# A change to a kernel

A Trainium2 kernel in Tile for eight cores. Each change is traced through the code before it is run; then its result is given, and at the end why.

## The inputs

From the reference program:

~~~python
D_MODEL = 1024
BATCH = 1
SEQ = 1024
DEPTH = 2
GRID_W = 64
CTX_LEN = 256
EPS = 1e-6
POOL_WINDOWS = (2, 4, 8, 16)
POOL_GROUP = D_MODEL // 16
POOL_WIDTH = len(POOL_WINDOWS) * POOL_GROUP
DIFF_HEAD_DIM = 64
DIFF_V_DIM = 2 * DIFF_HEAD_DIM
DIFF_HEADS = (D_MODEL - POOL_WIDTH) // DIFF_V_DIM
DIFF_WIDTH = DIFF_HEADS * DIFF_V_DIM
QK_WIDTH = DIFF_HEADS * 2 * DIFF_HEAD_DIM
EVEN_IN_WIDTH = POOL_WIDTH + 2 * QK_WIDTH + DIFF_WIDTH
SPLIT_IDX = [POOL_WIDTH, POOL_WIDTH + QK_WIDTH, POOL_WIDTH + 2 * QK_WIDTH]
KV_START = POOL_WIDTH + QK_WIDTH
Q_BLOCK = 128
ROPE_THETA = 10000.0
ROPE_AXIS_PAIRS = DIFF_HEAD_DIM // 4
CHUNK = 128
SG_WIDTH = 2 * D_MODEL
SG_GROUPS = 8
SG_GROUP_DIM = SG_WIDTH // SG_GROUPS
FFN_HIDDEN = 4 * D_MODEL
kernel_name = 'hybrid_pool_diffattn_sgmlp_prefix_dit'
_first_inputs = setup_float32
_narrow_inputs = setup_float32
~~~

The reference program's inputs, by name, type and shape, before any split over the cores:

~~~text
x: bfloat16 [1, 1024, 1024]
c: bfloat16 [1, 1024]
ctx: bfloat16 [1, 256, 1024]
c_ctx: bfloat16 [1024]
ada_w: bfloat16 [2, 1024, 6144]
ada_b: bfloat16 [2, 6144]
norm_mix_g: bfloat16 [2, 1024]
norm_ffn_g: bfloat16 [2, 1024]
ffn_w1: bfloat16 [2, 1024, 4096]
ffn_w2: bfloat16 [2, 4096, 1024]
ev_w_in: bfloat16 [1, 1024, 2560]
ev_w_out: bfloat16 [1, 1024, 1024]
pool_w: bfloat16 [1, 4, 64, 64]
pool_scale: bfloat16 [1, 256]
q_norm_g: bfloat16 [1, 64]
k_norm_g: bfloat16 [1, 64]
lam_q1: bfloat16 [1, 64]
lam_k1: bfloat16 [1, 64]
lam_q2: bfloat16 [1, 64]
lam_k2: bfloat16 [1, 64]
sub_norm_g: bfloat16 [1, 128]
od_w_in: bfloat16 [1, 1024, 4096]
sg_ln_g: bfloat16 [1, 2048]
sg_ln_b: bfloat16 [1, 2048]
sg_w: bfloat16 [1, 8, 128, 128]
sg_b: bfloat16 [1, 8, 128]
od_w_out: bfloat16 [1, 2048, 1024]
~~~

## The kernel

This version passes the check below.

~~~python
import math
import ml_dtypes
import numpy as np
import concourse.bass as bass
from concourse import mybir
from concourse.libnrt import PhysicalAddress, get_dma_mask_from_physical, logical_to_physical_core_id
F32 = mybir.dt.float32
BF = mybir.dt.bfloat16
HF = mybir.dt.float16
AF = mybir.ActivationFunctionType
ALU = mybir.AluOpType
AX = mybir.AxisListType
ALL = ("core_a", "core_b", "hbm")
D = 1024
NTOK = 1024
EPS = 1e-6
NH = 6
WINDOWS = (2, 4, 8, 16)
LAM_INIT = 0.8 - 0.6 * math.exp(0.0)
def input_shard_spec():
    return {
        "x": (None, ALL, None),
        "ctx": (None, ALL, None),
        "ffn_w1": (None, None, "hbm"),
        "ffn_w2": (None, "hbm", None),
        "ada_w": (None, None, ALL),
        "ada_b": (None, ALL),
    }
def _rope_tables():
    t = np.arange(NTOK)
    rows = (t // 64).astype(np.float32)
    cols = (t % 64).astype(np.float32)
    inv = (10000.0 ** (-np.arange(16, dtype=np.float32) / 16)).astype(np.float32)
    ang = np.concatenate([rows[:, None] * inv, cols[:, None] * inv], axis=-1)
    cos, sin = np.cos(ang), np.sin(ang)
    c = np.repeat(cos, 2, axis=1)
    s = np.stack([-sin, sin], axis=-1).reshape(NTOK, 64)
    return np.concatenate([c, s], axis=1).astype(np.float32)
def _pool_tables():
    main = np.zeros((8, 128, 4, 128), np.float32)
    halo = np.zeros((8, 128, 4, 128), np.float32)
    for r in range(8):
        for gi, w in enumerate(WINDOWS):
            for tl in range(128):
                t = r * 128 + tl
                lo, hi = max(t - w // 2, 0), min(t + w // 2, NTOK)
                for s in range(lo, hi):
                    v = 1.0 / (hi - lo)
                    sl = s - r * 128
                    if 0 <= sl < 128:
                        main[r, sl, gi, tl] += v
                    elif sl < 0:
                        halo[r, 64 + (r - 1) * 8 + sl + 8, gi, tl] += v
                    else:
                        halo[r, (r + 1) * 8 + sl - 128, gi, tl] += v
                main[r, tl, gi, tl] -= 1.0
    return main.reshape(8 * 128, 512), halo.reshape(8 * 128, 512)
def kernel(tc, ins, outs):
    nc = tc.nc
    out = outs[0]
    V, S, PE, G, SP = nc.vector, nc.scalar, nc.tensor, nc.gpsimd, nc.sync
    rope_d = nc.inline_tensor(_rope_tables(), name="rope_tab")
    pm, ph = _pool_tables()
    poolm_d = nc.inline_tensor(pm.astype(ml_dtypes.bfloat16), name="pool_main_tab")
    poolh_d = nc.inline_tensor(ph.astype(ml_dtypes.bfloat16), name="pool_halo_tab")
    id_d = nc.inline_tensor(np.eye(128).astype(ml_dtypes.bfloat16), name="ident_tab")
    seln = np.zeros((96, 2), np.float32)
    for p in range(96):
        if p % 32 < 4:
            seln[p, p % 2] = 1.0
    sel_d = nc.inline_tensor(seln.astype(np.float16), name="sel_tab")
    from contextlib import ExitStack
    with ExitStack() as st:
        common = st.enter_context(tc.sbuf_pool(name="common", bufs=1))
        ring = st.enter_context(tc.sbuf_pool(name="ring", bufs=9))
        work = st.enter_context(tc.sbuf_pool(name="work", bufs=2))
        attst = ExitStack()
        att = attst.enter_context(tc.sbuf_pool(name="att", bufs=1))
        awork = attst.enter_context(tc.sbuf_pool(name="awork", bufs=2))
        psS = st.enter_context(tc.psum_pool(name="psS", bufs=2))
        psT = st.enter_context(tc.psum_pool(name="psT", bufs=2))
        def big():
            return psS.tile([128, 1536], F32, name="pbig", tag="S")
        def small(dt=F32):
            return psT.tile([128, 512 if dt == F32 else 1024], dt, name="psmall", tag="t")
        S.preload_act_table_set("natural_log_exp_and_others")
        csb = common.tile([128, 2, 8], BF, name="csb")
        SP.dma_start(out=csb[:, 0, :], in_=ins["c"][0, :].rearrange("(p k) -> p k", p=128))
        S.dma_start(out=csb[:, 1, :], in_=ins["c_ctx"][:].rearrange("(p k) -> p k", p=128))
        sel = common.tile([96, 2], HF, name="sel")
        S.dma_start(out=sel[:], in_=sel_d[:, :])
        a0 = common.tile([128, 8, 768], BF, name="ada", tag="ada")
        av = ins["ada_w"][0].rearrange("(p k) n -> p k n", k=8)
        for q in range(4):
            SP.dma_start(out=a0[:, 2 * q:2 * q + 2, :], in_=av[:, 2 * q:2 * q + 2, :])
        xb = att.tile([128, D], BF, name="xb")
        SP.dma_start(out=xb[:], in_=ins["x"][0])
        xe = att.tile([32, D], BF, name="xe")
        SP.dma_start(out=xe[:], in_=ins["ctx"][0])
        NR = 48
        R_NM, R_NF, R_AB, R_SUB, R_PS = 0, 16, 32, 44, 45
        prow = att.tile([NR, 128], BF, name="prow")
        V.memset(prow[:], 0.0)
        ident = common.tile([128, 128], BF, name="ident")
        S.dma_start(out=ident[:], in_=id_d[:, :])
        S.dma_start(out=prow[R_AB:R_AB + 12, :], in_=ins["ada_b"][:, :].rearrange("l (k p) -> (l k) p", p=128))
        S.dma_start(out=prow[R_NM:R_NM + 16, :], in_=ins["norm_mix_g"][:, :].rearrange("l (k p) -> (l k) p", p=128))
        G.dma_start(out=prow[R_NF:R_NF + 16, :], in_=ins["norm_ffn_g"][:, :].rearrange("l (k p) -> (l k) p", p=128))
        G.dma_start(out=prow[R_SUB:R_SUB + 1, :], in_=ins["sub_norm_g"][:, :])
        G.dma_start(out=prow[R_PS:R_PS + 2, :], in_=ins["pool_scale"][:, :].rearrange("l (k p) -> (l k) p", p=128))
        identh = common.tile([128, 128], HF, name="identh")
        V.tensor_copy(out=identh[:], in_=ident[:])
        def ring_tile(n, gate, shape):
            t = ring.tile(shape, BF, name="wchunk", tag="w")
            return t
        def behind(dma, trigger):
            if trigger is not None:
                tc.add_manual_dep(dma.ins, trigger.ins.name,
                                  mybir.DependencyInfo(mybir.DependencyClass.Sync, mybir.DependencyReason.DATA),
                                  reason="exchange first")
        def load_cols(ap2d, c0, n=512, gate=None):
            t = ring_tile(n, gate, [128, 8, n])
            behind(SP.dma_start(out=t[:], in_=ap2d.rearrange("(k p) n -> p k n", p=128)[:, :, c0:c0 + n]), gate)
            return t
        def load_rows(ap2d, r0, gate=None):
            t = ring_tile(1024, gate, [128, 4, 1024])
            behind(SP.dma_start(out=t[:], in_=ap2d[r0:r0 + 512, :].rearrange("(k p) n -> p k n", p=128)), gate)
            return t
        w_in = ins["ev_w_in"][0]
        wi = {2: load_cols(w_in, 1024)}
        pid = S.partition_id()
        rope = att.tile([128, 128], F32, name="rope")
        gq = att.tile([128, 2, 64], BF, name="gq")
        poolm = att.tile([128, 4, 128], BF, name="poolm")
        poolh = att.tile([128, 4, 128], BF, name="poolh")
        eps = common.tile([128, 1], F32, name="eps")
        V.memset(eps[:], EPS)
        half = common.tile([128, 1], F32, name="half")
        V.memset(half[:], -0.5)
        ones = common.tile([128, 128], BF, name="ones")
        V.memset(ones[:], 1.0)
        onef = common.tile([1, 128], F32, name="onef")
        V.memset(onef[:], 1.0)
        def rsqrt(dst, src, scale):
            S.activation(out=dst, in_=src, func=AF.Ln, scale=scale, bias=eps[:dst.shape[0], :])
            S.activation(out=dst, in_=dst, func=AF.Exp, scale=-0.5)
        ctmp = common.tile([128, 16], F32, name="ctmp")
        cs = common.tile([128, 8, 32], BF, name="cs")
        V.memset(cs[:], 0.0)
        csf = common.tile([128, 2, 8], F32, name="csf")
        cflat = csb[:].rearrange("p a b -> p (a b)")
        V.tensor_scalar(out=ctmp[:], in0=cflat, scalar1=-1.0, scalar2=80.0, op0=ALU.mult, op1=ALU.min)
        S.activation(out=ctmp[:], in_=ctmp[:], func=AF.Exp)
        V.tensor_scalar_add(out=ctmp[:], in0=ctmp[:], scalar1=1.0)
        V.reciprocal(out=ctmp[:], in_=ctmp[:])
        V.tensor_mul(out=csf[:].rearrange("p a b -> p (a b)"), in0=ctmp[:], in1=cflat)
        csk = csf[:].rearrange("p b k -> p k b")
        V.tensor_copy(out=cs[:, :, 0:2], in_=csk)
        V.tensor_tensor(out=cs[:, :, 2:4], in0=csk, in1=cs[:, :, 0:2], op=ALU.subtract)
        pv = common.tile([128, NR], F32, name="pv")
        tp = small(BF)
        PE.transpose(out=tp[:, 0:NR], in_=prow[:], identity=ident[0:NR, 0:NR])
        V.tensor_copy(out=pv[:], in_=tp[:, 0:NR])
        modall = [common.tile([128, 8, 12], F32, name="modall0")]
        kT_all = att.tile([128, 8, 768], HF, name="kT_all")
        kc_all = att.tile([128, 8, 192], HF, name="kc_all")
        v_all = att.tile([128, 8, 768], BF, name="v_all")
        vc_all = [att.tile([128, 768], BF, name=f"vc{i}") for i in range(2)]
        uh_all = att.tile([128, 256], BF, name="uh_all")
        cc = attst.enter_context(tc.collective(
            replica_groups=[list(range(8))],
            shared_outs=[modall[0][:], kT_all[:], kc_all[:], v_all[:], vc_all[0][:], vc_all[1][:], uh_all[:]],
            sems=11))
        def bcast(i, dst, src, pat="R p f -> S p R f"):
            inc = cc.remote_dma_broadcast_einops(dst, src, remote_sem=cc.sems[i], repeat=pat, local_sem=cc.sems[10])
            cc.wait_inc(cc.sems[i], inc, acquire=[dst])
            sent.append(src)
            return cc.last_trigger
        sent = []
        def ada_gemv(l, aw, ncol):
            ps = big()
            for k in range(8):
                g = k % 3
                for hf in range(2):
                    PE.matmul(ps[32 * g:32 * g + 32, 512 * hf:512 * hf + 384], lhsT=cs[:, k, :],
                              rhs=aw[:, k, 384 * hf:384 * hf + 384], start=(k < 3), stop=(k >= 5))
            rows = work.tile([96, 768], HF, name="adarow", tag="adarow", bufs=1)
            S.copy(out=rows[:, 0:384], in_=ps[0:96, 0:384])
            V.tensor_copy(out=rows[:, 384:768], in_=ps[0:96, 512:896])
            p2 = small()
            for j in range(6):
                PE.matmul(p2[:, j * ncol:(j + 1) * ncol], lhsT=rows[:, j * 128:(j + 1) * 128],
                          rhs=sel[:, 0:ncol], start=True, stop=True)
            mm = common.tile([128, 6, ncol], F32, name=f"modm{l}")
            b = pv[:, R_AB + 6 * l:R_AB + 6 * l + 6]
            V.tensor_tensor(out=mm[:], in0=p2[:, 0:6 * ncol].rearrange("p (a b) -> p a b", b=ncol),
                            in1=b.unsqueeze(2).to_broadcast([128, 6, ncol]), op=ALU.add)
            return mm
        mm0 = ada_gemv(0, a0, 2)
        g0 = bcast(0, modall[0][:], mm0[:].rearrange("p a b -> p (a b)"))
        m0 = modall[0][:].rearrange("p r (a b) -> p (r a) b", b=2)
        for ch in (3, 0, 1, 4):
            wi[ch] = load_cols(w_in, ch * 512, gate=g0)
        S.dma_start(out=rope[:], in_=rope_d[bass.ds(pid * 128, 128), :])
        S.dma_start(out=gq[:, 0, :], in_=ins["q_norm_g"][0:1, :].to_broadcast([128, 64]))
        S.dma_start(out=gq[:, 1, :], in_=ins["k_norm_g"][0:1, :].to_broadcast([128, 64]))
        lamt = common.tile([1, 4, 64], BF, name="lamt")
        for i, n in enumerate(("lam_q1", "lam_q2", "lam_k1", "lam_k2")):
            G.dma_start(out=lamt[:, i, :], in_=ins[n][:, :])
        wp = att.tile([128, 2, 128], BF, name="wp")
        V.memset(wp[:], 0.0)
        for g in range(4):
            o = 64 * (g % 2)
            G.dma_start(out=wp[o:o + 64, g // 2, o:o + 64], in_=ins["pool_w"][0, g])
        S.dma_start(out=poolm[:].rearrange("p a b -> p (a b)"), in_=poolm_d[bass.ds(pid * 128, 128), :])
        S.dma_start(out=poolh[:].rearrange("p a b -> p (a b)"), in_=poolh_d[bass.ds(pid * 128, 128), :])
        def norm_rows(src, n, dt):
            junk = work.tile([128, D], BF, name="sqjunk", tag="sqjunk", bufs=1)
            ss = work.tile([128, 1], F32, name="ss", tag="ss")
            S.activation(out=junk[0:n, :], in_=src, func=AF.Square, accum_out=ss[0:n, :])
            rs = work.tile([128, 1], F32, name="rs", tag="rs")
            rsqrt(rs[0:n, :], ss[0:n, :], 1.0 / D)
            xn = awork.tile([128, D], dt, name="xn", tag="xn")
            V.tensor_scalar_mul(out=xn[0:n, :], in0=src, scalar1=rs[0:n, :])
            return xn
        def mod_scale(dst, g0, sc):
            V.scalar_tensor_tensor(out=dst, in0=sc, scalar=1.0, in1=pv[:, g0:g0 + 8], op0=ALU.add, op1=ALU.mult)
        def modulate8(dst, halves, sc, sh):
            for j in range(4):
                S.activation(out=dst[:, j, :], in_=halves[0][:, j * 128:(j + 1) * 128], func=AF.Identity,
                             scale=sc[:, j:j + 1], bias=sh[:, j:j + 1])
                k = 4 + j
                V.tensor_scalar(out=dst[:, k, :], in0=halves[1][:, j * 128:(j + 1) * 128], scalar1=sc[:, k:k + 1],
                                scalar2=sh[:, k:k + 1], op0=ALU.mult, op1=ALU.add)
        xn = norm_rows(xb[:], 128, HF)
        xne = norm_rows(xe[:], 32, HF)
        tp = small(HF)
        for k in range(8):
            PE.transpose(out=tp[:, k * 32:(k + 1) * 32], in_=xne[0:32, k * 128:(k + 1) * 128], identity=identh[0:32, 0:32])
        xeTs = att.tile([128, 8, 32], HF, name="xeTs")
        V.tensor_copy(out=xeTs[:].rearrange("p a b -> p (a b)"), in_=tp[:, 0:256])
        xT = []
        for hf in range(2):
            tp = small(HF)
            for j in range(4):
                k = 4 * hf + j
                PE.transpose(out=tp[:, j * 128:(j + 1) * 128], in_=xn[:, k * 128:(k + 1) * 128], identity=identh[:])
            xT.append(tp)
        x32 = common.tile([128, D], F32, name="x32")
        G.tensor_copy(out=x32[:], in_=xb[:])
        sv = common.tile([128, 2, 8], F32, name="sv0")
        for b in range(2):
            mod_scale(sv[:, b, :], R_NM, m0[:, 8:16, b])
        hT = att.tile([128, 8, 128], HF, name="hT")
        modulate8(hT, xT, sv[:, 0, :], m0[:, 0:8, 0])
        heT = att.tile([128, 8, 32], HF, name="heT")
        het = att.tile([128, 8, 32], F32, name="het")
        V.tensor_tensor(out=het[:], in0=xeTs[:], in1=sv[:, 1, :].unsqueeze(2).to_broadcast([128, 8, 32]), op=ALU.mult)
        V.tensor_tensor(out=heT[:], in0=het[:], in1=m0[:, 0:8, 1].unsqueeze(2).to_broadcast([128, 8, 32]), op=ALU.add)
        CS = att.tile([128, 2, 2, 64], F32, name="CS")
        for i, sc in ((1, 1.0), (0, 0.125)):
            gi = gq[:, i, :]
            gsw = gi.rearrange("p (a b) -> p a b", b=2)[:, :, ::-1]
            V.scalar_tensor_tensor(out=CS[:, i, 0, :], in0=rope[:, 0:64], scalar=sc, in1=gi, op0=ALU.mult, op1=ALU.mult)
            V.scalar_tensor_tensor(out=CS[:, i, 1, :].rearrange("p (a b) -> p a b", b=2),
                                   in0=rope[:, 64:128].rearrange("p (a b) -> p a b", b=2), scalar=sc,
                                   in1=gsw, op0=ALU.mult, op1=ALU.mult)
        def proj(segs):
            ps = big()
            for (pc, ch, cc0, n) in segs:
                for k in range(8):
                    PE.matmul(ps[:, pc:pc + n], lhsT=hT[:, k, :], rhs=wi[ch][:, k, cc0:cc0 + n], start=(k == 0), stop=(k == 7))
            return ps
        def qk_norm_rope(src, n, ng, i, do_rope):
            w = ng * 64
            raw = awork.tile([128, 768], F32, name="qkraw", tag="qkraw", bufs=1)
            S.copy(out=raw[0:n, 0:w], in_=src)
            src = raw[0:n, 0:w]
            s3 = src.rearrange("p (a b) -> p a b", b=64)
            sq = awork.tile([128, 768], F32, name="sq", tag="sq", bufs=1)
            S.activation(out=sq[0:n, 0:w], in_=src, func=AF.Square)
            ss = awork.tile([128, 12], F32, name="ss12", tag="ss12")
            u = awork.tile([128, 768], F32, name="ropeu", tag="ropeu", bufs=1)
            u3 = u[0:n, 0:w].rearrange("p (a b) -> p a b", b=64)
            res = awork.tile([128, 768], HF, name="roper", tag="roper")
            r3 = res[0:n, 0:w].rearrange("p (a b) -> p a b", b=64)
            if do_rope:
                cb = CS[:, i, 0, :].unsqueeze(1).to_broadcast([128, ng, 64])
                V.tensor_tensor(out=u3, in0=s3, in1=cb, op=ALU.mult)
                V.reduce_sum(out=ss[0:n, 0:ng], in_=sq[0:n, 0:w].rearrange("p (a b) -> p a b", b=64), axis=AX.X)
                t2 = awork.tile([128, 768], F32, name="ropet", tag="ropet", bufs=1)
                t4 = t2[:].rearrange("p (a b) -> p a b", b=64).rearrange("p a (c d) -> p a c d", d=2)
                s4 = s3.rearrange("p a (c d) -> p a c d", d=2)
                sb4 = CS[:, i, 1, :].rearrange("p (c d) -> p c d", d=2)
                for d in range(2):
                    V.tensor_tensor(out=t4[:, :, :, d], in0=s4[:, :, :, 1 - d],
                                    in1=sb4[:, :, d].unsqueeze(1).to_broadcast([128, 12, 32]), op=ALU.mult)
                V.tensor_add(out=u[:], in0=u[:], in1=t2[:])
            else:
                gb = gq[0:n, i, :].unsqueeze(1).to_broadcast([n, ng, 64])
                V.reduce_sum(out=ss[0:n, 0:ng], in_=sq[0:n, 0:w].rearrange("p (a b) -> p a b", b=64), axis=AX.X)
                V.tensor_tensor(out=u3, in0=s3, in1=gb, op=ALU.mult)
            rsqrt(ss[0:n, 0:ng], ss[0:n, 0:ng], 1.0 / 64)
            rb = ss[0:n, 0:ng].unsqueeze(2).to_broadcast([n, ng, 64])
            V.tensor_tensor(out=r3, in0=u3, in1=rb, op=ALU.mult)
            return res
        kps = proj([(0, 2, 0, 512), (512, 3, 0, 256)])
        kr = qk_norm_rope(kps[:, 0:768], 128, 12, 1, True)
        cps = big()
        for k in range(8):
            for g in range(2):
                PE.matmul(cps[32 * g:32 * g + 32, 0:512], lhsT=heT[:, k, :], rhs=wi[2 + g][:, k, :], start=(k == 0), stop=(k == 7))
        ktp = small(HF)
        for h in range(NH):
            PE.transpose(out=ktp[:, h * 128:(h + 1) * 128], in_=kr[:, h * 128:(h + 1) * 128], identity=identh[:])
        kT = att.tile([128, 768], HF, name="kT")
        S.copy(out=kT[:], in_=ktp[:, 0:768])
        bcast(1, kT_all[:], kT[:])
        kcr = qk_norm_rope(cps[0:64, 0:512], 64, 8, 1, False)
        vc_m = att.tile([96, 512], BF, name="vc_m")
        S.copy(out=vc_m[32:64, 256:512], in_=cps[32:64, 256:512])
        qps = proj([(256, 0, 256, 256), (512, 1, 0, 512)])
        kcp = small(HF)
        for i in range(4):
            PE.transpose(out=kcp[:, i * 64:(i + 1) * 64], in_=kcr[0:64, i * 128:(i + 1) * 128], identity=identh[0:64, 0:64])
        kcT = att.tile([128, 192], HF, name="kcT")
        kc3 = kcp[:, 0:256].rearrange("p (i b) -> p i b", b=64)
        S.copy(out=kcT[:, 0:128].rearrange("p (i b) -> p i b", b=32), in_=kc3[:, :, 0:32])
        S.copy(out=kcT[:, 128:192].rearrange("p (i b) -> p i b", b=32), in_=kc3[:, 0:2, 32:64])
        bcast(2, kc_all[:], kcT[:])
        qr = qk_norm_rope(qps[:, 256:1024], 128, 12, 0, True)
        vps = proj([(256, 3, 256, 256), (512, 4, 0, 512)])
        v_m = att.tile([128, 768], BF, name="v_m")
        S.copy(out=v_m[:], in_=vps[:, 256:1024])
        bcast(3, v_all[:], v_m[:])
        cps2 = small()
        for k in range(8):
            PE.matmul(cps2[64:96, :], lhsT=heT[:, k, :], rhs=wi[4][:, k, :], start=(k == 0), stop=(k == 7))
        S.copy(out=vc_m[64:96, :], in_=cps2[64:96, :])
        for t in range(2):
            bcast(4 + 2 * t, vc_all[t][:, 0:256], vc_m[32 + 16 * t:48 + 16 * t, 256:512], "R p f -> S (R p) f")
            bcast(5 + 2 * t, vc_all[t][:, 256:768], vc_m[64 + 16 * t:80 + 16 * t, :], "R p f -> S (R p) f")
        ups = small()
        for k in range(8):
            PE.matmul(ups[:, 0:256], lhsT=hT[:, k, :], rhs=wi[0][:, k, 0:256], start=(k == 0), stop=(k == 7))
        ub = att.tile([128, 256], BF, name="ub")
        S.copy(out=ub[:], in_=ups[:, 0:256])
        bcast(8, uh_all[0:64, :], ub[0:8, :], "R p f -> S (R p) f")
        gate = bcast(9, uh_all[64:128, :], ub[120:128, :], "R p f -> S (R p) f")
        wo = [load_rows(ins["ev_w_out"][0], r * 512, gate=gate) for r in range(2)]
        a1 = common.tile([128, 8, 768], BF, name="ada1", tag="ada")
        behind(SP.dma_start(out=a1[:], in_=ins["ada_w"][1].rearrange("(p k) n -> p k n", k=8)), gate)
        qtp = small(HF)
        for h in range(NH):
            PE.transpose(out=qtp[:, h * 128:(h + 1) * 128], in_=qr[:, h * 128:(h + 1) * 128], identity=identh[:])
        qT = att.tile([128, NH, 128], HF, name="qT")
        S.copy(out=qT[:].rearrange("p a b -> p (a b)"), in_=qtp[:, 0:768])
        def ffn_load(l, gate=None):
            return ([load_cols(ins["ffn_w1"][l], i * 512, gate=gate) for i in range(4)],
                    [load_rows(ins["ffn_w2"][l], i * 512, gate=gate) for i in range(4)])
        fw0 = ffn_load(0, gate)
        lprod = common.tile([1, 2, 64], F32, name="lprod")
        V.tensor_mul(out=lprod[:], in0=lamt[:, 0:2, :], in1=lamt[:, 2:4, :])
        lsum = common.tile([1, 2], F32, name="lsum")
        V.reduce_sum(out=lsum[:], in_=lprod[:], axis=AX.X)
        S.activation(out=lsum[:], in_=lsum[:], func=AF.Exp)
        lam1 = common.tile([1, 1], F32, name="lam1")
        V.tensor_tensor(out=lam1[:], in0=lsum[:, 1:2], in1=lsum[:, 0:1], op=ALU.subtract)
        V.tensor_scalar_add(out=lam1[:], in0=lam1[:], scalar1=-LAM_INIT)
        lps = small()
        PE.matmul(lps[:, 0:1], lhsT=onef[:], rhs=lam1[:], start=True, stop=True)
        nlam = common.tile([128, 1], F32, name="nlam")
        V.tensor_copy(out=nlam[:], in_=lps[:, 0:1])
        def gate_bcast(mod_ap, name):
            gcol = work.tile([128, 8], BF, name="gcol", tag="gcol")
            V.tensor_copy(out=gcol[:], in_=mod_ap)
            gt = common.tile([128, D], BF, name=name)
            for h in range(2):
                ps = small()
                for k in range(4):
                    kk = 4 * h + k
                    PE.matmul(ps[:, k * 128:(k + 1) * 128], lhsT=gcol[:, kk:kk + 1].to_broadcast([128, 128]),
                              rhs=ident[:], start=True, stop=True)
                S.copy(out=gt[:, h * 512:(h + 1) * 512], in_=ps[:])
            return gt
        G1 = gate_bcast(m0[:, 16:24, 0], "G1_0")
        G2 = gate_bcast(m0[:, 40:48, 0], "G2_0")
        subg = common.tile([128, 1], F32, name="subg")
        V.tensor_scalar_mul(out=subg[:], in0=pv[:, R_SUB:R_SUB + 1], scalar1=1.0 - LAM_INIT)
        catT = common.tile([128, 8, 128], BF, name="catT")
        def pool_branch():
            pps = small()
            for g in range(4):
                o = 64 * (g % 2)
                dst = pps[o:o + 64, (g // 2) * 128:(g // 2 + 1) * 128]
                PE.matmul(dst, lhsT=ub[:, g * 64:(g + 1) * 64], rhs=poolm[:, g, :], start=True, stop=False)
                PE.matmul(dst, lhsT=uh_all[:, g * 64:(g + 1) * 64], rhs=poolh[:, g, :], start=False, stop=True)
            pT = att.tile([128, 256], BF, name="pT")
            V.tensor_copy(out=pT[:], in_=pps[:, 0:256])
            yps = small()
            for i in range(2):
                PE.matmul(yps[:, i * 128:(i + 1) * 128], lhsT=wp[:, i, :], rhs=pT[:, i * 128:(i + 1) * 128], start=True, stop=True)
            for i in range(2):
                V.tensor_scalar_mul(out=catT[:, i, :], in0=yps[:, i * 128:(i + 1) * 128], scalar1=pv[:, R_PS + i:R_PS + i + 1])
        class Head:
            def __init__(self, h):
                self.h = h
                self.ps, self.p = [None, None], [None, None]
            def alloc(self):
                self.sums = awork.tile([128, 4], F32, name="sums", tag="sums", bufs=5)
                self.nmx = awork.tile([128, 2], F32, name="nmx", tag="nmx")
            def qk(self, c):
                h = self.h
                ps = big()
                lo = 64 * c
                lhsT = qT[lo:lo + 64, h, :]
                for ch in range(2):
                    PE.matmul(ps[:, ch * 512:(ch + 1) * 512], lhsT=lhsT,
                              rhs=kT_all[lo:lo + 64, 4 * ch:4 * ch + 4, h * 128:(h + 1) * 128], start=True, stop=True)
                cview = kc_all[lo:lo + 64, :, h * 32:(h + 1) * 32]
                for t in range(2):
                    PE.matmul(ps[:, 1024 + t * 128:1024 + (t + 1) * 128], lhsT=lhsT,
                              rhs=cview[:, :, t * 16:(t + 1) * 16], start=True, stop=True)
                self.ps[c] = ps
            def mx(self, c):
                V.reduce_max(out=self.nmx[:, c:c + 1], in_=self.ps[c][:, 0:1280], axis=AX.X, negate=True)
            def ex(self, c):
                self.p[c] = awork.tile([128, 1280], BF, name=f"p{c}", tag=f"p{c}")
                S.activation(out=self.p[c][:], in_=self.ps[c][:, 0:1280], func=AF.Exp, bias=self.nmx[:, c:c + 1],
                             accum_out=self.sums[:, c:c + 1])
            def ratio(self):
                sums = self.sums
                V.reciprocal(out=sums[:, 2:4], in_=sums[:, 0:2])
                rat = awork.tile([128, 1], F32, name="rat", tag="rat")
                V.scalar_tensor_tensor(out=rat[:], in0=sums[:, 0:1], scalar=nlam[:], in1=sums[:, 3:4], op0=ALU.mult, op1=ALU.mult)
                self.dg = awork.tile([128, 128], BF, name="dg", tag="dg")
                G.tensor_scalar_mul(out=self.dg[:], in0=ident[:], scalar1=rat[:])
            PIECES = ((0, 4), (4, 3), (7, 3))
            def tr(self, piece):
                if piece == 2:
                    self.wT = awork.tile([128, 10, 128], BF, name="wT", tag="wT")
                    self.tps = [None] * 3
                b0, nb = self.PIECES[piece]
                tps = small()
                for i in range(nb):
                    ks = slice((b0 + i) * 128, (b0 + i + 1) * 128)
                    PE.matmul(tps[:, i * 128:(i + 1) * 128], lhsT=self.p[0][:, ks], rhs=ident[:], start=True, stop=False)
                    PE.matmul(tps[:, i * 128:(i + 1) * 128], lhsT=self.p[1][:, ks], rhs=self.dg[:], start=False, stop=True)
                self.tps[piece] = tps
            def ev(self, piece):
                b0, nb = self.PIECES[piece]
                dst = self.wT[:, b0:b0 + nb, :].rearrange("p a b -> p (a b)")
                if piece == 2:
                    V.tensor_copy(out=dst, in_=self.tps[piece][:, 0:nb * 128])
                else:
                    S.copy(out=dst, in_=self.tps[piece][:, 0:nb * 128])
            def av(self):
                h = self.h
                aps = small()
                for kk in range(10):
                    rhs = v_all[:, kk, h * 128:(h + 1) * 128] if kk < 8 else vc_all[kk - 8][:, h * 128:(h + 1) * 128]
                    PE.matmul(aps[:, 0:128], lhsT=self.wT[:, kk, :], rhs=rhs, start=(kk == 0), stop=(kk == 9))
                self.aps = aps
            def apc(self):
                self.o = awork.tile([128, 128], F32, name="ao", tag="ao", bufs=3)
                V.tensor_copy(out=self.o[:], in_=self.aps[:, 0:128])
            def sq(self):
                junk = awork.tile([128, 128], BF, name="ajunk", tag="ajunk")
                ss = awork.tile([128, 1], F32, name="ass", tag="ass")
                S.activation(out=junk[:], in_=self.o[:], func=AF.Square, scale=self.sums[:, 2:3], accum_out=ss[:])
                G.tensor_scalar(out=ss[:], in0=ss[:], scalar1=1.0 / 128, scalar2=EPS, op0=ALU.mult, op1=ALU.add)
                G.tensor_tensor(out=ss[:], in0=ss[:], in1=half[:], op=ALU.pow)
                self.rs = ss
            def scale(self):
                self.a = awork.tile([128, 128], BF, name="aout", tag="aout")
                V.tensor_scalar(out=self.a[:], in0=self.o[:], scalar1=self.sums[:, 2:3], scalar2=self.rs[:],
                                op0=ALU.mult, op1=ALU.mult)
            def atr(self):
                self.atp = small(BF)
                PE.transpose(out=self.atp[:, 0:128], in_=self.a[:], identity=ident[:])
            def cat(self):
                V.tensor_scalar_mul(out=catT[:, 2 + self.h, :], in0=self.atp[:, 0:128], scalar1=subg[:])
        heads = [Head(h) for h in range(NH)]
        def at(h):
            return heads[h] if 0 <= h < NH else None
        def do(h, what, *a):
            hd = at(h)
            if hd is not None:
                getattr(hd, what)(*a)
        yp = None
        def outproj(ks):
            for hf in range(2):
                for k in ks:
                    PE.matmul(yp[:, hf * 512:(hf + 1) * 512], lhsT=catT[:, k, :],
                              rhs=wo[k // 4][:, k % 4, hf * 512:(hf + 1) * 512], start=(k == 0), stop=(k == 7))
        ET = mybir.EngineType
        with tc.issue_after(gate.ins), tc.manual_schedule(engines={ET.PE, ET.Activation, ET.DVE}):
            heads[0].alloc()
            heads[0].qk(0)
            heads[0].qk(1)
            for h in range(NH):
                if h + 1 < NH:
                    heads[h + 1].alloc()
                do(h, "mx", 0)
                do(h, "ex", 0)
                do(h - 1, "ratio")
                do(h - 2, "av")
                do(h, "mx", 1)
                do(h, "ex", 1)
                do(h - 1, "tr", 2)
                do(h + 1, "qk", 0)
                do(h - 3, "scale")
                do(h - 2, "apc")
                do(h - 1, "tr", 0)
                do(h - 1, "ev", 2)
                do(h - 3, "atr")
                do(h - 3, "cat")
                do(h - 1, "tr", 1)
                do(h + 1, "qk", 1)
                do(h - 1, "ev", 0)
                do(h - 1, "ev", 1)
                do(h - 2, "sq")
                if h == 2:
                    pool_branch()
            yp = big()
            a, b, l = heads[3], heads[4], heads[5]
            l.ratio()
            b.av()
            l.tr(2)
            b.apc()
            l.tr(0)
            l.ev(2)
            a.scale()
            l.ev(0)
            l.tr(1)
            l.ev(1)
            b.sq()
            l.av()
            a.atr()
            a.cat()
            l.apc()
            b.scale()
            l.sq()
            b.atr()
            b.cat()
            outproj(range(0, 6))
            l.scale()
            outproj([6])
            l.atr()
            l.cat()
            outproj([7])
            dmy = common.tile([1, 1], F32, name="dmy")
            S.activation(out=dmy[:], in_=l.a[0:1, 0:1], func=AF.Gelu)
        cc.wait_inc(cc.sems[10], 10 * nc.gpsimd.remote_dma_broadcast_local_sem_inc, acquire_for_writing=sent, block_collective=True)
        attst.close()
        late = st.enter_context(tc.sbuf_pool(name="late", bufs=1, reuse_waits="tile"))
        modall1 = late.tile([128, 8, 6], F32, name="modall1")
        h2p = [late.tile([128, 8, 128], BF, name=f"h2p{l}") for l in range(2)]
        yrecv = [late.tile([128, D], BF, name=f"yrecv{l}") for l in range(2)]
        out_all = [late.tile([128, 8, 512], BF, name=f"out_all{i}") for i in range(2)]
        cc2 = st.enter_context(tc.collective(
            replica_groups=[list(range(8))],
            shared_outs=[t[:] for t in h2p + yrecv + out_all + [modall1]], sems=7))
        def pair_send(i, dst, src):
            for arm in tc.SwitchCoreId([mybir.EngineType.Pool], n=128):
                tgt = logical_to_physical_core_id(arm.logical ^ 1, arm.node_id_4, trn_type="TRN2")
                pa = PhysicalAddress.from_phys(tgt)
                cc2.remote_dma(dst, src, remote_sem=cc2.sems[i], pid=pa.pnc, routing_id=pa.rid,
                               dma_engine_mask=get_dma_mask_from_physical(arm.pa.phys, tgt))
            cc2.wait_inc(cc2.sems[i], 16, acquire=[dst])
        def res_norm(yp, gt, gcol, sc, sh, dt=BF):
            s8 = work.tile([128, 8], F32, name="s8", tag="s8")
            mod_scale(s8[:], gcol, sc)
            ss = work.tile([128, 2], F32, name="ss2", tag="ss2")
            xr = work.tile([128, D], BF, name="xr", tag="xr", bufs=1)
            ts = []
            for hf in range(2):
                sl = slice(hf * 512, (hf + 1) * 512)
                t = work.tile([128, 512], F32, name="rt", tag="rt")
                V.tensor_tensor(out=t[:], in0=yp[:, sl], in1=gt[:, sl], op=ALU.mult)
                V.tensor_add(out=xr[:, sl], in0=x32[:, sl], in1=t[:])
                junk = work.tile([128, D], BF, name="sqjunk", tag="sqjunk", bufs=1)
                S.activation(out=junk[:, sl], in_=xr[:, sl], func=AF.Square, accum_out=ss[:, hf:hf + 1])
                ts.append(t)
            rs = work.tile([128, 1], F32, name="rs2", tag="rs2")
            V.tensor_tensor(out=rs[:], in0=ss[:, 0:1], in1=ss[:, 1:2], op=ALU.add)
            V.tensor_scalar(out=rs[:], in0=rs[:], scalar1=1.0 / D, scalar2=EPS, op0=ALU.mult, op1=ALU.add)
            G.tensor_tensor(out=rs[:], in0=rs[:], in1=half[:], op=ALU.pow)
            dg = work.tile([128, 128], HF, name="rdg", tag="rdg", bufs=1)
            V.tensor_scalar_mul(out=dg[:], in0=identh[:], scalar1=rs[:])
            hs = []
            for hf in range(2):
                tp = small()
                for j in range(4):
                    k = 4 * hf + j
                    PE.matmul(tp[:, j * 128:(j + 1) * 128], lhsT=xr[:, k * 128:(k + 1) * 128], rhs=dg[:], start=True, stop=True)
                hs.append(tp)
            h2 = work.tile([128, 8, 128], BF, name="h2T", tag="h2T")
            modulate8(h2, hs, s8, sh)
            for hf in range(2):
                sl = slice(hf * 512, (hf + 1) * 512)
                V.tensor_add(out=x32[:, sl], in0=x32[:, sl], in1=ts[hf][:])
            return h2
        def ffn(l, h2, fw, between=None):
            w1, w2 = fw
            pair_send(2 * l, h2p[l][:], h2[:])
            acts = [late.tile([128, 16, 128], BF, name=f"act{i}", tag=f"act{i}") for i in range(2)]
            def up(i, who):
                hsrc = (h2, h2p[l])[who]
                hp = small()
                for j in range(4):
                    for k in range(8):
                        PE.matmul(hp[:, j * 128:(j + 1) * 128], lhsT=w1[i][:, k, j * 128:(j + 1) * 128], rhs=hsrc[:, k, :],
                                  start=(k == 0), stop=(k == 7))
                r = work.tile([128, 512], BF, name="relu", tag="relu")
                S.activation(out=r[:], in_=hp[:], func=AF.Relu)
                V.tensor_mul(out=acts[who][:, 4 * i:4 * i + 4, :].rearrange("p a b -> p (a b)"), in0=r[:], in1=r[:])
            for i, who in ((0, 0), (1, 0), (2, 0), (0, 1), (1, 1), (2, 1), (3, 1), (3, 0)):
                up(i, who)
                if between and (i, who) == (1, 0):
                    between()
            def down(ps, who, hf, last):
                for j in range(16):
                    PE.matmul(ps[:, hf * 512:(hf + 1) * 512], lhsT=acts[who][:, j, :],
                              rhs=w2[j // 4][:, j % 4, hf * 512:(hf + 1) * 512], start=(j == 0), stop=(last and j == 15))
            pp = big()
            ysend = work.tile([128, D], BF, name="ysend", tag="ysend", bufs=1)
            for hf in range(2):
                down(pp, 1, hf, True)
                sl = slice(hf * 512, (hf + 1) * 512)
                if hf == 0:
                    S.copy(out=ysend[:, sl], in_=pp[:, sl])
                else:
                    S.copy(out=ysend[:, 512:768], in_=pp[:, 512:768])
                    V.tensor_copy(out=ysend[:, 768:1024], in_=pp[:, 768:1024])
            pair_send(2 * l + 1, yrecv[l][:], ysend[:])
            po = big()
            for hf in range(2):
                down(po, 0, hf, False)
                PE.matmul(po[:, hf * 512:(hf + 1) * 512], lhsT=ident[:], rhs=yrecv[l][:, hf * 512:(hf + 1) * 512],
                          start=False, stop=True)
            return po
        h2 = res_norm(yp, G1, R_NF, m0[:, 32:40, 0], m0[:, 24:32, 0])
        odv = [load_cols(ins["od_w_in"][0], 2048 + i * 512) for i in range(4)]
        odu = [load_cols(ins["od_w_in"][0], i * 512) for i in range(4)]
        odo = [load_rows(ins["od_w_out"][0], i * 512) for i in range(4)]
        def second_ada():
            mm1 = ada_gemv(1, a1, 1)
            inc = cc2.remote_dma_broadcast_einops(modall1[:], mm1[:].rearrange("p a b -> p (a b)"), remote_sem=cc2.sems[6],
                                                  repeat="R p f -> S p R f")
            cc2.wait_inc(cc2.sems[6], inc, acquire=[modall1[:]])
        po = ffn(0, h2, fw0, second_ada)
        m1 = modall1[:].rearrange("p r a -> p (r a)")
        lng = late.tile([128, 2048], BF, name="lng")
        S.dma_start(out=lng[:], in_=ins["sg_ln_g"][0:1, :].to_broadcast([128, 2048]))
        sgw = late.tile([128, 8, 128], BF, name="sgw")
        S.dma_start(out=sgw[:], in_=ins["sg_w"][0].rearrange("g m n -> m g n"))
        e_l = late.tile([2, 2048], BF, name="e_l")
        V.memset(e_l[:], 1.0)
        S.dma_start(out=e_l[0:1, :], in_=ins["sg_ln_b"][0:1, :])
        e_r = late.tile([2, 1024], BF, name="e_r")
        S.dma_start(out=e_r[1:2, :], in_=ins["sg_b"][0:1].rearrange("o g m -> o (g m)"))
        sgwT = late.tile([128, 8, 128], BF, name="sgwT")
        h3 = res_norm(po, G2, R_NM + 8, m1[:, 8:16], m1[:, 0:8])
        fw1 = ffn_load(1)
        vv = late.tile([128, 2048], BF, name="vv")
        stats = common.tile([128, 4, 6], F32, name="stats")
        for i in range(4):
            vp = small()
            for k in range(8):
                PE.matmul(vp[:], lhsT=h3[:, k, :], rhs=odv[i][:, k, :], start=(k == 0), stop=(k == 7))
            S.activation(out=vv[:, i * 512:(i + 1) * 512], in_=vp[:], func=AF.Gelu)
            V.bn_stats(out=stats[:, i, :], in_=vv[:, i * 512:(i + 1) * 512])
        mv = common.tile([128, 2], F32, name="mv")
        V.bn_aggr(out=mv[:], in_=stats[:].rearrange("p a b -> p (a b)"))
        lrs = common.tile([128, 1], F32, name="lrs")
        V.tensor_scalar_add(out=lrs[:], in0=mv[:, 1:2], scalar1=EPS)
        G.tensor_tensor(out=lrs[:], in0=lrs[:], in1=half[:], op=ALU.pow)
        vh = late.tile([128, 2048], BF, name="vh")
        V.tensor_scalar(out=vh[:], in0=vv[:], scalar1=mv[:, 0:1], scalar2=lrs[:], op0=ALU.subtract, op1=ALU.mult)
        V.tensor_mul(out=vh[:], in0=vh[:], in1=lng[:])
        uT = late.tile([128, 16, 128], BF, name="uT")
        for i in range(4):
            up_ = small()
            for j in range(4):
                for k in range(8):
                    PE.matmul(up_[:, j * 128:(j + 1) * 128], lhsT=odu[i][:, k, j * 128:(j + 1) * 128], rhs=h3[:, k, :],
                              start=(k == 0), stop=(k == 7))
            S.activation(out=uT[:, 4 * i:4 * i + 4, :].rearrange("p a b -> p (a b)"), in_=up_[:], func=AF.Gelu)
            if i == 0:
                stp = small(BF)
                for g in range(8):
                    PE.transpose(out=stp[:, g * 128:(g + 1) * 128], in_=sgw[:, g, :], identity=ident[:])
                V.tensor_copy(out=sgwT[:].rearrange("p a b -> p (a b)"), in_=stp[:])
            if i == 1:
                for hf in range(2):
                    rps = small()
                    PE.matmul(rps[0:1, :], lhsT=ones[:, 0:1], rhs=sgwT[:, 4 * hf:4 * hf + 4, :].rearrange("p a b -> p (a b)"),
                              start=True, stop=True)
                    V.tensor_copy(out=e_r[0:1, hf * 512:(hf + 1) * 512], in_=rps[0:1, :])
            if i == 2:
                G1b = gate_bcast(m1[:, 16:24], "G1_1")
                G2b = gate_bcast(m1[:, 40:48], "G2_1")
        zT = late.tile([128, 16, 128], BF, name="zT")
        yp = big()
        def mix(i):
            mp = small()
            for j in range(4):
                ct = 4 * i + j
                g = ct // 2
                dst = mp[:, j * 128:(j + 1) * 128]
                PE.matmul(dst, lhsT=vh[:, ct * 128:(ct + 1) * 128], rhs=sgwT[:, g, :], start=True, stop=False)
                PE.matmul(dst, lhsT=e_l[:, ct * 128:(ct + 1) * 128], rhs=e_r[:, g * 128:(g + 1) * 128], start=False, stop=True)
            V.tensor_tensor(out=zT[:, 4 * i:4 * i + 4, :].rearrange("p a b -> p (a b)"), in0=mp[:],
                            in1=uT[:, 4 * i:4 * i + 4, :].rearrange("p a b -> p (a b)"), op=ALU.mult)
        def od_out(i, hf):
            for j in range(4):
                PE.matmul(yp[:, hf * 512:(hf + 1) * 512], lhsT=zT[:, 4 * i + j, :],
                          rhs=odo[i][:, j, hf * 512:(hf + 1) * 512], start=(i == 0 and j == 0), stop=(i == 3 and j == 3))
        mix(0)
        mix(1)
        od_out(0, 0)
        mix(2)
        od_out(1, 0)
        mix(3)
        od_out(2, 0)
        od_out(3, 0)
        for i in range(4):
            od_out(i, 1)
        h4 = res_norm(yp, G1b, R_NF + 8, m1[:, 32:40], m1[:, 24:32])
        po = ffn(1, h4, fw1)
        o4 = out[0].rearrange("(r p) d -> p r d", p=128)
        for hf in range(2):
            sl = slice(hf * 512, (hf + 1) * 512)
            t = work.tile([128, 512], F32, name="rt", tag="rt")
            V.tensor_tensor(out=t[:], in0=po[:, sl], in1=G2b[:, sl], op=ALU.mult)
            xo = late.tile([128, 512], BF, name=f"xo{hf}")
            V.tensor_add(out=xo[:], in0=x32[:, sl], in1=t[:])
            inc = cc2.remote_dma_broadcast_einops(out_all[hf][:], xo[:], remote_sem=cc2.sems[4 + hf], repeat="R p f -> S p R f")
            cc2.wait_inc(cc2.sems[4 + hf], inc, acquire=[out_all[hf][:]])
            SP.dma_start(out=o4[:, :, sl], in_=out_all[hf][:])
~~~

## The check

Each version is built for the chip and then run in the instruction-level simulator with its race detector on. The run must end, and the outputs must be finite and agree with the reference within bounds. A version can fail by a data race, a semaphore race, a deadlock, NaN or inf, wrong values, a read of memory that it has not written, or a refusal by the build. The simulator fills memory that was never written with NaN and refuses most reads of bytes that still belong to an earlier tile. Tile gives a tile its slot at its first write; tiles of one tag take their slots in the order in which the code first writes them, while other ready work may be reordered; a deadlock over slots is found when the kernel is built. The race detector takes semaphore waits and drains, with what follows from them, as order. Queue order serves between TensorE's matmuls and transposes, except in the row-tile case below; on another engine it does not order a compute instruction's write after an earlier compute instruction's read, whatever the distance. It also counts as data races, when nothing orders them, two engines on one PSUM bank and 32-partition quadrant, reads included; two matmuls from different row tiles of one tiling mode into one bank and quadrant; and two Pool instructions in which different Q7 cores both read or both write the same 16 partitions, the cores being counted from each operand's start partition. A wait on an engine's compute instruction covers its earlier compute instructions. Most reads of SBUF or PSUM bytes last written under another tensor's name are refused, padding included.

## Change 1, to the kernel above

~~~diff
--- before.py
+++ after.py
@@ -220,7 +220,7 @@
             S.activation(out=junk[0:n, :], in_=src, func=AF.Square, accum_out=ss[0:n, :])
             rs = work.tile([128, 1], F32, name="rs", tag="rs")
             rsqrt(rs[0:n, :], ss[0:n, :], 1.0 / D)
-            xn = awork.tile([128, D], dt, name="xn", tag="xn")
+            xn = awork.tile([128, D], dt, name="xn", tag="xn", bufs=1)
             V.tensor_scalar_mul(out=xn[0:n, :], in0=src, scalar1=rs[0:n, :])
             return xn
         def mod_scale(dst, g0, sc):
@@ -353,8 +353,11 @@
         qtp = small(HF)
         for h in range(NH):
             PE.transpose(out=qtp[:, h * 128:(h + 1) * 128], in_=qr[:, h * 128:(h + 1) * 128], identity=identh[:])
-        qT = att.tile([128, NH, 128], HF, name="qT")
-        S.copy(out=qT[:].rearrange("p a b -> p (a b)"), in_=qtp[:, 0:768])
+        qT = [att.tile([128, NH, 128], HF, name=f"qT{c}") for c in range(2)]
+        for c in range(2):
+            G.memset(qT[c][64 * (1 - c):64 * (2 - c)], 0.0)
+        S.copy(out=qT[0][0:64].rearrange("p a b -> p (a b)"), in_=qtp[0:64, 0:768])
+        V.tensor_copy(out=qT[1][64:128].rearrange("p a b -> p (a b)"), in_=qtp[64:128, 0:768])
         def ffn_load(l, gate=None):
             return ([load_cols(ins["ffn_w1"][l], i * 512, gate=gate) for i in range(4)],
                     [load_rows(ins["ffn_w2"][l], i * 512, gate=gate) for i in range(4)])
@@ -412,12 +415,11 @@
             def qk(self, c):
                 h = self.h
                 ps = big()
-                lo = 64 * c
-                lhsT = qT[lo:lo + 64, h, :]
+                lhsT = qT[c][:, h, :]
                 for ch in range(2):
                     PE.matmul(ps[:, ch * 512:(ch + 1) * 512], lhsT=lhsT,
-                              rhs=kT_all[lo:lo + 64, 4 * ch:4 * ch + 4, h * 128:(h + 1) * 128], start=True, stop=True)
-                cview = kc_all[lo:lo + 64, :, h * 32:(h + 1) * 32]
+                              rhs=kT_all[:, 4 * ch:4 * ch + 4, h * 128:(h + 1) * 128], start=True, stop=True)
+                cview = kc_all[:, :, h * 32:(h + 1) * 32]
                 for t in range(2):
                     PE.matmul(ps[:, 1024 + t * 128:1024 + (t + 1) * 128], lhsT=lhsT,
                               rhs=cview[:, :, t * 16:(t + 1) * 16], start=True, stop=True)
~~~

### Trace

1. The diff, hunk by hunk.
 - Hunk 1: `xn` in `norm_rows` gets `bufs=1`. Pool `awork` (default 2), tag "xn", tile `[128, 1024]` HF, 2048 bytes per partition per slot.
 - Hunk 2: `qT` becomes a list of two `[128, 6, 128]` HF tiles, `qT0` and `qT1`, in `att` (bufs=1). Two GpSimd memsets are added, and the one ScalarE copy out of `qtp` is split into a ScalarE copy of partitions 0-63 and a VectorE copy of 64-127.
 - Hunk 3: `Head.qk` uses `qT[c][:, h, :]` as stationary operand and all 128 partitions of `kT_all` and `kc_all` as moving operand, so K goes from 64 to 128. The output `ps`, tag "S", keeps its columns.

2. Hunk 1, the writers. `norm_rows` runs twice: `xn = norm_rows(xb[:], 128, HF)`, then `xne = norm_rows(xe[:], 32, HF)`. Each call makes one tile of tag "xn", first written by `V.tensor_scalar_mul(out=xn[0:n, :], ...)`. With one slot, `xn` takes it first and `xne` second. The write of `xne` must therefore wait until `xn` is released, which is after its last accessor.

3. The readers of `xn`. They are the eight transposes in `for hf in range(2)`, with `in_=xn[:, k * 128:(k + 1) * 128]`: k = 0..3 into the first `tp = small(HF)` of that loop and k = 4..7 into the second. The last one is k = 7. No other line reads `xn`. So `xne` cannot be written before the transpose of k = 7 has run.

4. The readers of `xne`. They stand earlier in the code: `tp = small(HF)`, then eight transposes with `in_=xne[0:32, ...]`, then `V.tensor_copy(out=xeTs..., in_=tp[:, 0:256])`. Can the scheduler lift the `xn` transposes above the `xne` ones? They share no data, and ready work on PE may be reordered, so data dependences alone permit it. The PSUM tag has to be examined before this closes.

5. Tag "t" of `psT` (bufs=2). `small` always uses tag "t". In code order the tiles here are: T0 for `pv` (transpose of `prow`), T1 for `p2` in `ada_gemv(0, ...)`, T2 for the `xne` transposes, T3 for `xn` k = 0..3, T4 for `xn` k = 4..7. A tile receives its slot at its first write, and tiles of one tag are first written in code order. T3 therefore may not be first written before T2 is.
 - T0 is released after `V.tensor_copy(out=pv[:], ...)` and T1 after the `mm` add, so two slots are free when T2 is due. Space in the pool is not the obstacle; the order is.
 - T2's first write is the transpose of `xne` at k = 0. It needs the bytes of `xne`.

6. Closing the circle:
 - `xne` write waits for the release of `xn` (single slot of tag "xn").
 - The release of `xn` waits for the transposes into T3 and T4.
 - The first write of T3 waits its turn behind the first write of T2 (tag "t").
 - The first write of T2 waits for the `xne` write.
 Does any edge give way? A different slot for `xne`: `bufs=1` is explicit on the tag and both tiles use it. A different tag for T2: `small(HF)` passes tag "t" unconditionally. An earlier release of `xn`: G's `x32` copy reads `xb`, not `xn`, so it neither helps nor hurts, and all eight transposes remain accessors. No edge gives way, whatever the timing. With two slots, `xne` had its own and the circle did not exist. This is a slot cycle that the build finds.

7. Hunk 2, bounds of the memsets. At c = 0 the slice is `64:128` of `qT0`; at c = 1 it is `0:64` of `qT1`. The copies then write `qT0[0:64]` and `qT1[64:128]`. Each tile is fully covered: 64 zeroed plus 64 copied partitions, each row 6 × 128 = 768 elements, matching `qtp[..., 0:768]`. The operands of the memsets are SBUF, which GpSimd may write. No byte of either tile is read unwritten.

8. The two Pool memsets touch different tiles and disjoint partitions, so no two Q7 cores share 16 partitions through them. The split copies read one PSUM bank (768 HF elements are 1536 bytes) from ScalarE in quadrants 0-1 and VectorE in quadrants 2-3. The Trainium skill's PSUM page says engines in different quadrants of one bank may run together, and Tile serializes same-bank pairs of two engines anyway. No race here. The copies write 2-byte elements to SBUF, so the narrow PSUM-write rule does not apply.

9. Hunk 3, the algebra. For c = 0 the contraction over 128 rows has zeros in rows 64-127 of `qT0`, so only rows 0-63 of `kT_all` count, the same as the former `lo = 0`. For c = 1 rows 64-127 count. Could zero meet NaN in the unused half? `kT_all` comes from `kT[128, 768]`, whose 128 rows are all written by `S.copy(out=kT[:], ...)`. `kcT` has columns 0-127 and 128-191 written on all 128 partitions from `kcp`, itself filled by 128-row transposes. Every row is finite, so the products are zero.
 - Shapes: the moving operand is `[128, 4, 128]` = 512 columns for each `ch`, and `[128, 8, 16]` = 128 for each `t`. Outputs end at column 1280, and each matmul stays in one bank (0-511, 512-1023, 1024-1279). Both operands now start at partition 0, so the row tile is the full array and no two row tiles meet in one bank.

10. Space. `awork` loses 2048 bytes per partition and `att` gains 1536, a net fall of 512. No overflow.

11. Ranking. Hunks 2 and 3 close: operands legal, bytes written, sums unchanged. Hunk 1 closes a cycle between the single slot of tag "xn" and the code order of tag "t": `xne` cannot be written until `xn` is transposed, and `xn` cannot be transposed into its PSUM tiles until the `xne` transposes have opened theirs. It holds on every schedule and is met at the build, before any data moves. The forecast is a deadlock over slots.

Verdict before the run: it deadlocks (chance of passing: 3 in 100).

### Result

The version deadlocked.

~~~text
concourse.bass_interp.DeadlockException: Deadlock detected!
Tile xn_251 (needed by I-252, InstTensorScalarPtr from kernel.py::224) is waiting for a slot of tag 'xn' (without tag= or offset=, a tile's tag is its name) of pool 'awork' (bufs=1); all of that tag's slots are held by xn_243.
If the tiles on a line above must be live at the same time, raise bufs= for their tag or give some of them another tag.
Core 0, ins I-254, InstMatmult from kernel.py::239 deadlocked waiting for instruction I-252, InstTensorScalarPtr from kernel.py::224 to complete in instruction I-254
Core 0, ins I-255, InstMatmult from kernel.py::239 deadlocked waiting for instruction I-252, InstTensorScalarPtr from kernel.py::224 to complete in instruction I-255
Core 0, ins I-255, InstMatmult from kernel.py::239 deadlocked waiting for instruction I-254, InstMatmult from kernel.py::239 to start in instruction I-255
Core 0, ins I-256, InstMatmult from kernel.py::239 deadlocked waiting for instruction I-254, InstMatmult from kernel.py::239 to start in instruction I-256
Core 0, ins I-257, InstMatmult from kernel.py::239 deadlocked waiting for instruction I-255, InstMatmult from /
~~~

## Trying a fix

Step 6 holds: xn_251 is `xne`, xn_243 is `xn`, and I-252 waits for the one slot; the message is cut. `xn` should be made after the `xne` transposes. Likely hidden: the Pool memset at partition 64 uses cores 0-3 where `x32`'s copy uses 4-7; full-height memsets align them.

~~~diff
--- before.py
+++ after.py
@@ -233,5 +233,4 @@
                 V.tensor_scalar(out=dst[:, k, :], in0=halves[1][:, j * 128:(j + 1) * 128], scalar1=sc[:, k:k + 1],
                                 scalar2=sh[:, k:k + 1], op0=ALU.mult, op1=ALU.add)
-        xn = norm_rows(xb[:], 128, HF)
         xne = norm_rows(xe[:], 32, HF)
         tp = small(HF)
@@ -240,4 +239,5 @@
         xeTs = att.tile([128, 8, 32], HF, name="xeTs")
         V.tensor_copy(out=xeTs[:].rearrange("p a b -> p (a b)"), in_=tp[:, 0:256])
+        xn = norm_rows(xb[:], 128, HF)
         xT = []
         for hf in range(2):
@@ -356,5 +356,5 @@
         qT = [att.tile([128, NH, 128], HF, name=f"qT{c}") for c in range(2)]
         for c in range(2):
-            G.memset(qT[c][64 * (1 - c):64 * (2 - c)], 0.0)
+            G.memset(qT[c][:], 0.0)
         S.copy(out=qT[0][0:64].rearrange("p a b -> p (a b)"), in_=qtp[0:64, 0:768])
         V.tensor_copy(out=qT[1][64:128].rearrange("p a b -> p (a b)"), in_=qtp[64:128, 0:768])
~~~

The single slot of tag 'xn' now serves `xne` until its transposes, then `xn`; tag "t" keeps its order, so no cycle remains. `sqjunk` merely changes hands in the other order. The full memsets overlap the later copies, a write after a write that Tile orders, and every Q7 core keeps its native partitions. Space is unchanged. The remaining risk is the split copy out of one PSUM bank, which Tile serializes. Chance of passing: 88 in 100.

The patched version passed the check.

The run confirms that `bufs=1` holds once `xn` is made after the `xne` transposes. The patch cures the slot cycle; the patched version was not run on a chip. It gives up writing `xn` before those transposes, and the copies into `qT` now wait for full-height memsets. The second hazard, called likely, is unproven; the check reported no other fault in the patched version.

## Why change 1 failed

Two rules decide the case, both from the check's text: a tile takes its slot at its first write, and tiles of one tag are first written in code order. Before the change, the two slots that `awork` gives by default let `xne` be written while `xn` still waited for its transposes. With one slot, a tile's readers must be able to run before the next tile's write; here the order of tag "t" holds the readers of `xn` behind those of `xne`, which need that write.

On a chip. The build stops while the instructions are being ordered, so no program exists and nothing reaches a chip.

The trace in hindsight. The forecast was right. Steps 2 to 6 decided it, and they hold. The order in step 5, T0 for `pv`, T1 for `p2`, then T2 to T4, is the code's. The message settles the wait for the "xn" slot; it does not print the tag "t" edge, which rests on the stated slot rule. Step 8 compares the two Pool memsets with each other, but not with the copy into `x32`, where cores counted from partition 64 would differ; no run showed a race there. `qT0` and `qT1` with the full contraction stand in the patched version, which passed, so that run agrees with step 9; the half-height memsets that step 7 reads were not in it.

To carry over. When a tag's `bufs` is lowered to 1, find for each tile the earlier tile whose slot it must take, and check whether any accessor of the earlier tile must wait, directly or through data, a stated dependency or another tag's code order, for the write of the later one.
